# A change to a kernel

A Trainium2 kernel in raw Bass. Each change is traced through the code before it is run; then its result is given, and at the end why.

## The inputs

From the reference program:

~~~python
D_MODEL = 1024
BATCH = 1
SEQ = 128
DEPTH = 2
DEC_BATCH = 1
DEC_SEQ = 512
PAST_LEN = 128
GRID_W = 64
EPS = 1e-6
CONV_W = 512
CONV_K = 3
GLA_HEADS = 4
GLA_DK = 128
GLA_DV = 128
GLA_QK_W = GLA_HEADS * GLA_DK
GLA_W = GLA_HEADS * GLA_DV
GLA_RANK = 16
GLA_TAU = 16.0
GLA_CHUNK = 64
ATT_HEADS = 8
ATT_KV_HEADS = 2
ATT_GROUP = ATT_HEADS // ATT_KV_HEADS
HEAD_DIM = 64
ATT_W = ATT_HEADS * HEAD_DIM
KV_W = ATT_KV_HEADS * HEAD_DIM
WINDOW = 128
BLOCK = 128
ROPE_THETA = 10000.0
N_BRANCH = 3
BRANCH_W = 512
N_EXPERT_GROUPS = 4
EXPERTS_PER_GROUP = 4
N_EXPERTS = N_EXPERT_GROUPS * EXPERTS_PER_GROUP
TOP_K = 2
D_EXPERT = 256
SPLITS = (CONV_W, CONV_W, CONV_W, GLA_QK_W, GLA_QK_W, GLA_W, GLA_W, GLA_RANK, GLA_RANK, ATT_W, KV_W, KV_W, D_MODEL, D_MODEL, D_MODEL)
N_IN = sum(SPLITS)
NEG_INF = -1e30
kernel_name = "hybrid_diffusion_prefix_step"
_drawn_inputs = setup_inputs
def setup_inputs(seed: int = 0) -> dict:
    key = jax.random.key(seed)
    ks = jax.random.split(key, 27)
    D = D_MODEL
    def nrm(i, shape, scale):
        return jax.random.normal(ks[i], shape, jnp.float32) * scale
    return {
        "x_prompt": nrm(0, (BATCH, SEQ, D), 1.0),
        "x_sample": nrm(1, (DEC_BATCH, DEC_SEQ, D), 1.0),
        "state_gla": nrm(2, (DEC_BATCH, DEPTH, 2, GLA_HEADS, GLA_DK, GLA_DV), 0.5),
        "cache_k": nrm(3, (DEC_BATCH, DEPTH, PAST_LEN, ATT_KV_HEADS, HEAD_DIM), 1.0),
        "cache_v": nrm(4, (DEC_BATCH, DEPTH, PAST_LEN, ATT_KV_HEADS, HEAD_DIM), 1.0),
        "c": nrm(5, (DEC_BATCH, D), 1.0),
        "c_ctx": nrm(6, (D,), 1.0),
        "w_ada": nrm(7, (DEPTH, D, 6 * D), 0.5 * D ** -0.5),
        "b_ada": nrm(8, (DEPTH, 6 * D), 0.02),
        "norm1_g": 1.0 + nrm(9, (DEPTH, D), 0.02),
        "norm2_g": 1.0 + nrm(10, (DEPTH, D), 0.02),
        "w_in": nrm(11, (DEPTH, D, N_IN), D ** -0.5),
        "conv_w": nrm(12, (DEPTH, CONV_K, CONV_W), CONV_K ** -0.5),
        "gla_w_gate": nrm(13, (DEPTH, 2, GLA_RANK, GLA_QK_W), GLA_RANK ** -0.5),
        "gla_b_gate": 1.0 + nrm(14, (DEPTH, 2, GLA_QK_W), 0.5),
        "gla_norm_g": 1.0 + nrm(15, (DEPTH, GLA_W), 0.02),
        "attn_sink": nrm(16, (DEPTH, ATT_HEADS), 0.5),
        "w_branch": nrm(17, (DEPTH, N_BRANCH, BRANCH_W, D), BRANCH_W ** -0.5),
        "w_out": nrm(18, (DEPTH, D, D), D ** -0.5),
        "w_route_group": nrm(19, (DEPTH, D, N_EXPERT_GROUPS), D ** -0.5),
        "b_route_group": nrm(20, (DEPTH, N_EXPERT_GROUPS), 0.01),
        "w_route_expert": nrm(21, (DEPTH, D, N_EXPERTS), D ** -0.5),
        "b_route_expert": nrm(22, (DEPTH, N_EXPERTS), 0.01),
        "w_exp_gate": nrm(23, (DEPTH, N_EXPERTS, D, D_EXPERT), D ** -0.5),
        "w_exp_up": nrm(24, (DEPTH, N_EXPERTS, D, D_EXPERT), D ** -0.5),
        "w_exp_down": nrm(25, (DEPTH, N_EXPERTS, D_EXPERT, D), D_EXPERT ** -0.5),
        "final_norm_g": 1.0 + nrm(26, (D,), 0.02),
    }
def setup_inputs(seed=0):
    import zlib
    import numpy as np
    out = dict(_drawn_inputs(seed))
    spreads = {}
    factors = {'state_gla': 8.0,
     'cache_k': 3.459,
     'cache_v': 3.142,
     'norm2_g': 3.519,
     'gla_norm_g': 5.393,
     'attn_sink': 8.0,
     'b_route_group': 8.0,
     'b_route_expert': 8.0,
     'final_norm_g': 2.796}
    for name, (base, spread) in spreads.items():
        noise = np.random.default_rng([zlib.crc32(name.encode()), seed]).standard_normal(out[name].shape)
        drawn = base * np.exp(spread * noise) if base else spread * noise
        out[name] = jnp.asarray(drawn.astype(out[name].dtype))
    for name, factor in factors.items():
        out[name] = (out[name] * factor).astype(out[name].dtype)
    return out
~~~

## The kernel

This version passes the check below. Parts that the changes do not touch are left out, as marked.

~~~python
from contextlib import ExitStack
import numpy as np
import concourse.bass as bass
import concourse.mybir as mybir
F32 = mybir.dt.float32
F32R = mybir.dt.float32r
I32 = mybir.dt.int32
BF16 = mybir.dt.bfloat16
U32 = mybir.dt.uint32
ALU = mybir.AluOpType
ACT = mybir.ActivationFunctionType
AX = mybir.AxisListType
P = 128
DEPTH, D = 2, 1024
KC = D // P
SAMPLE, PROMPT = 512, 128
TOK = SAMPLE + PROMPT
TILES = TOK // P
PT = TILES - 1
GRID_W = 64
EPS = 1e-6
CONV_W, CONV_K = 512, 3
HEADS, DK, DV, CHUNK = 4, 128, 128, 64
NCH = TOK // CHUNK
HT = TOK // 2
SCH = SAMPLE // CHUNK
RANK, TAU = 16, 16.0
AH, KVH, HD = 8, 2, 64
BR_W = 512
NG, EPG = 4, 4
NE = NG * EPG
FE = 256
SLOTS = P
BIG = 1e30
SET = 1
SPLITS = (CONV_W, CONV_W, CONV_W, HEADS * DK, HEADS * DK, HEADS * DV, HEADS * DV, RANK, RANK, AH * HD, KVH * HD, KVH * HD, D, D, D)
(C_AB, C_AC, C_AH, C_GQ, C_GK, C_GV, C_GR, C_LF, C_LB, C_TQ, C_TK, C_TV, C_MA, C_MB, C_MC) = [
    sum(SPLITS[:i]) for i in range(len(SPLITS))]
ADA_BLOCKS = 6
ADA = ADA_BLOCKS * KC
U_V, U_R, U_TV, U_LR, U_GLA = 0, 4, 8, 9, 10
U_K = U_GLA + 2 * HEADS
U_Q = U_K + KVH
U_CONV = U_Q + AH // 2
U_M = U_CONV + 3 * CONV_W // P
U_OUT = U_M + 6 * KC
UNITS = U_OUT + 8
RAW, SPL = 6, 3
EXU = 12
ONEHOTS = 8
ROUND_UNITS = NE // 2 * EXU
CONST = {}
# ... lines 53 to 57 left out
CONST_RES = _at
# ... lines 59 to 61 left out
CONST_COLS = _at
def shape_constants():
    t = np.zeros((P, CONST_COLS), np.float32)
    def put(name, v):
        a, n = CONST[name]
        t[:, a:a + n] = v
# ... lines 68 to 98 left out
def ds(a, n):
    return bass.ds(a, n)
def build(nc, a, out_yp, out_ys, out_st, out_ck, out_cv):
    with ExitStack() as ctx:
        ctx.enter_context(nc.allow_non_contiguous_dma(reason="small vectors, one element per partition"))
        sems = []
        def sem(name):
            sems.append(ctx.enter_context(nc.semaphore(name)))
            return sems[-1]
        def gather_sem(name):
            return ctx.enter_context(nc.semaphore(name))
        s_start = ctx.enter_context(nc.semaphore("semaphores_set"))
        base = [(nc.sbuf_base + 63) // 64 * 64]
        def at(name, shape, dt, offset):
            return nc.alloc_sbuf_tensor_at(name, shape, dt, offset=offset)
        def room(nbytes):
            o = base[0]
            base[0] += (nbytes + 31) // 32 * 32
            return o
        def own(name, shape, dt=F32):
            return at(name, shape, dt, room((2 if dt == BF16 else 4) * int(np.prod(shape[1:]))))
        ROW = 4 * TOK
# ... lines 121 to 124 left out
        o_m = room(5 * ROW)
        raw = own("raw", [P, RAW, 1024])
        w_hi = own("w_hi", [P, SPL, 1024], F32R)
        w_lo = own("w_lo", [P, SPL, 1024], F32R)
        con = own("con", [P, CONST_RES])
        condT = own("condT", [P, KC, 2])
        conv_w = own("conv_w", [P, CONV_W // P, CONV_K])
        b_gate = own("b_gate", [P, 2, HEADS])
        sink = own("sink", [P, AH])
        w_rt = own("w_rt", [P, KC, NG + NE])
        b_rt = own("b_rt", [P, NG + NE])
        small = own("small", [P, 64])
        tri_b = own("tri_b", [P, 2 * P], BF16)
        tok_b = own("tok_b", [P, TILES, 2], BF16)
        info = own("info", [P, 2 * DEPTH + 2], I32)
        assert base[0] <= nc.sbuf_usable_end, (base[0], nc.sbuf_usable_end)
        def C(name):
            c, n = CONST[name]
            return con[:, c:c + n]
# ... lines 144 to 171 left out
        E_ = at("E_", [P, 2, TOK], F32, o_yhi + 2 * ROW)
        En = at("En", [P, 2, TOK], F32, o_yhi + 8 * ROW)
        attm = at("attm", [P, 2, TILES, P], F32, o_yhi + 10 * ROW)
        NST = 12
# ... lines 176 to 183 left out
        ckd = at("ckd", [P, KVH, 2, HD], F32, o_m + 10752)
        s_sb = at("s_sb", [P, 2, TILES, 4 * P], F32, o_w + 20480 + 2560 - 23040)
        tv_end = o_w + 9 * ROW
        KCOLS = P + TOK
# ... lines 188 to 213 left out
        def rt(name, shape, dt=F32):
            o = _rt[0]
            _rt[0] += (4 * int(np.prod(shape[1:])) + 31) // 32 * 32
            assert _rt[0] <= o_m + 5 * ROW
            return at(name, shape, dt, o)
# ... lines 219 to 252 left out
        cr = rt("cr", [P, 1])
        crf = rt("crf", [P, 2])
        sidx = rt("sidx", [P, NE], I32)
        stok = rt("stok", [P, NE])
        ss, sd, rstd = small[:, 0:5], small[:, 5:10], small[:, 10:15]
        g_ss, g_ln, g_rs = small[:, 15:20], small[:, 20:25], small[:, 25:30]
        a_mx, a_nm, a_rs, a_es, a_rd = (small[:, 30 + 5 * i:35 + 5 * i] for i in range(5))
        ps = ctx.enter_context(nc.psum_tensor("ps", [P, 8, 512], F32))
        psf = ps[:, :, :].rearrange("p b c -> p (b c)")
        def pair(i, n=TOK, m=P):
            return psf[0:m, 1024 * i:1024 * i + n]
        def two(i, m=P):
            return ps[0:m, 2 * i:2 * i + 2, 0:HT]
        def in_two(ap):
            return ap.rearrange("p (a n) -> p a n", a=2)
        mod_d = nc.dram_tensor("mod_scratch", (ADA_BLOCKS, 2, D), F32, kind="Internal").ap()
        x_d = nc.dram_tensor("x_scratch", (TOK, D), F32, kind="Internal").ap()
        h2_d = nc.dram_tensor("h2_scratch", (TOK, D), F32, kind="Internal").ap()
        ye_d = nc.dram_tensor("expert_scratch", (NE * SLOTS, D), F32, kind="Internal").ap()
        s_held = {e.engine: sem(f"held_{i}") for i, e in enumerate((nc.sync, nc.gpsimd, nc.scalar, nc.vector, nc.tensor))}
        s_x0 = sem("x_cond_loaded")
        s_out_tile = sem("projected_tile")
        s_const, s_init, s_cond = sem("consts_loaded"), sem("init_done"), sem("cond_ready")
        s_raw = [sem(f"raw_loaded{i}") for i in range(RAW)]
        s_rawx = [sem(f"raw_expert_loaded{i}") for i in range(RAW)]
        s_lay, s_lay2, s_lay3 = sem("layer_rows_loaded"), sem("layer_consts_loaded"), sem("gla_consts_loaded")
        s_ada, s_mrow = sem("ada_unit_used"), sem("mod_row_ready")
# ... lines 280 to 289 left out
        s_st0 = [sem(f"state_loaded{i}") for i in range(2)]
        s_y = sem("y_ready")
        s_kraw, s_rot, s_rope, s_kt, s_kc, s_qc = (sem(n) for n in (
            "attn_raw_copied", "attn_rotated", "attn_roped", "attn_keys_turned", "attn_keys_copied", "attn_prompt_copied"))
        s_sc, s_sce, s_nm, s_ex, s_p, s_pt, s_pte, s_ao = (sem(n) for n in (
            "attn_scores", "attn_scores_taken", "attn_max", "attn_exp", "attn_probs", "attn_probs_turned", "attn_pT_copied", "attn_out"))
        s_cc, s_cu, s_cy = sem("conv_c_copied"), sem("conv_u_ready"), sem("conv_y_taken")
# ... lines 297 to 319 left out
        def u_cols(u):
            if u == U_LR:
                return KC * 2 * RANK
            if U_M <= u < U_OUT and (u - U_M) % 2 == 1:
                return 4 * P
            return 1024
        def set_semaphores(eng, i):
            for s in sems[i::5]:
                eng.sem_inc(s, SET)
            eng.drain()
            eng.sem_inc(s_start, 1)
            eng.wait_ge(s_start, 5)
            hold(eng)
        def hold(eng):
            eng.sem_inc(s_held[eng.engine])
        def rounds_before(eng, l):
            hold(eng)
            return eng.value_load(info[0:1, ds(l * 2, 1)], min_val=0, max_val=5 * DEPTH)
        def rounds_now(eng, l):
            return eng.value_load(info[0:1, ds(l * 2 + 1, 1)], min_val=1, max_val=5)
        def span(b):
            if b == PT:
                return P, 2 * P
            return (P if b == 0 else 0), (3 * P if b == PT - 1 else 4 * P)
        def tiles_of(t):
            return (TILES + 1) // 2 if t % 2 == 0 else TILES // 2
        def h_tiles(b):
            return {3: (0, 1), 4: (2, 3), 5: (4,)}.get(b, ())
        def ktiles(b):
            lo_, hi_ = span(b)
            return (hi_ - lo_) // P
        @block.sync
        def _(sp):
# ... lines 353 to 357 left out
            def feature_unit(l, u, col, width=P):
                slot = u % RAW
                dst = raw[:, slot, 0:KC * width].rearrange("p (k n) -> p k n", k=KC)
                return sp.dma_start(dst, w_in_u[:, ds(l * KC, KC), col:col + width])
            def token_unit(l, u, j, src, col):
                dst = raw[:, u % RAW, :].rearrange("p (k n) -> p k n", k=2)
                return sp.dma_start(dst, src[:, ds(l * KC + 2 * j, 2), col:col + 512])
            def free_slot(l, u):
                if u < RAW:
                    sp.wait_ge(s_ada, SET + l * ADA + ADA - RAW + u + 1)
                else:
                    sp.wait_ge(s_split, SET + l * UNITS + u - RAW + 1)
            with sp.Fori(0, DEPTH) as l:
# ... lines 371 to 376 left out
                for u in range(ADA):
# ... lines 378 to 383 left out
                    if u == 5:
# ... lines 385 to 400 left out
                        for j in range(CONV_K):
                            sp.dma_start(conv_w[:, :, j], a["conv_w"].rearrange("l j (c p) -> p (l j) c", p=P)[
                                :, ds(l * CONV_K + j, 1), :]).then_inc(s_lay2, 16)
                        sp.dma_start(sink[:, :], a["attn_sink"][ds(l, 1), :].broadcast_to([P, AH])).then_inc(s_lay2, 16)
                        sp.dma_start(w_rt[:, :, 0:NG], a["w_route_group"].rearrange("l (k p) n -> p (l k) n", p=P)[
                            :, ds(l * KC, KC), :]).then_inc(s_lay2, 16)
# ... lines 407 to 481 left out
        def raw_value(l, u):
            slot = u % RAW
            fills = ADA // RAW
            per_layer = fills + sum(1 + (U_K <= v < U_Q) for v in range(UNITS) if v % RAW == slot)
            here = fills + sum(1 + (U_K <= v < U_Q) for v in range(u + 1) if v % RAW == slot)
            return l * (16 * per_layer) + 16 * here
        @block.gpsimd
        def _(pool):
            set_semaphores(pool, 1)
            nc.gpsimd.memset(info[:, :], 0).then_inc(s_init, 1)
            def split(l, u, value=None, cols=None):
                slot, ring = u % RAW, u % SPL
                n = u_cols(u) if cols is None else cols
                pool.wait_ge(s_raw[slot], SET + (raw_value(l, u) if value is None else value[0]))
                if value is None:
                    if u >= SPL:
                        pool.wait_ge(s_used, SET + l * UNITS + u - SPL + 1)
                else:
                    pool.wait_ge(s_used, SET + value[1])
                hold(pool)
                nc.gpsimd.tensor_copy(w_hi[:, ring, 0:n], raw[:, slot, 0:n])
                pool.drain()
                nc.gpsimd.tensor_tensor(w_lo[:, ring, 0:n], raw[:, slot, 0:n], w_hi[:, ring, 0:n].bitcast(F32),
                                        ALU.subtract).then_inc(s_split, 1)
            with pool.Fori(0, DEPTH) as l:
                done = None
                pool.wait_ge(s_done, SET + l)
                for u in range(U_M):
                    split(l, u)
                hold(pool)
                with pool.Fori(0, KC) as n:
                    for j in range(6):
                        split(l, U_M + j, (raw_value(l, U_M + j) + n * 16, l * UNITS + U_M + n * 6 + j - SPL + 1),
                              u_cols(U_M + j))
                for u in range(U_OUT, UNITS):
                    split(l, u)
                pool.wait_ge(s_info, SET + l + 1)
                done = rounds_before(pool, l)
                now = rounds_now(pool, l)
                for i in range(2):
                    pool.wait_ge(s_h2s[i], SET + 16 * tiles_of(i) * (l + 1))
                hold(pool)
                with pool.Fori(0, now) as r:
                    g = done + r
                    pool.wait_ge(r_slots, SET + 2 * g + 2)
                    for e in range(NE):
                        if e >= 2:
                            pool.wait_ge(r_T, SET + g * NE + e - 1)
                        else:
                            pool.wait_ge(r_T, SET + g * NE)
                        hold(pool)
                        nc.gpsimd.indirect_dma_start(
                            out=xg[:, e % 2, :], out_offset=None, in_=h2_d,
                            in_offset=bass.IndirectOffsetOnAxis(ap=sidx[:, e:e + 1].bitcast(U32), axis=0)).then_inc(r_xg[e % 2], 16)
                    for i in range(2):
                        pool.wait_ge(r_ys[i], SET + (g + 1) * (16 * NE // 2))
                    for t in range(TILES):
                        if t >= 2:
                            pool.wait_ge(r_added, SET + g * TILES + t - 1)
                        for k in range(2):
                            hold(pool)
                            nc.gpsimd.indirect_dma_start(
                                out=yg[:, t % 2, k, :], out_offset=None, in_=ye_d,
                                in_offset=bass.IndirectOffsetOnAxis(ap=pos[:, k, t:t + 1].bitcast(U32), axis=0)).then_inc(s_yg[t % 2], 16)
        @block.scalar
        def _(act):
            set_semaphores(act, 2)
            A = nc.scalar.activation
            xs = a["x_sample"].rearrange("b (t p) d -> p (b t) d", p=P)
            act.dma_start(x[:, 0:PT, :], xs).then_inc(s_x0, 16)
            act.dma_start(x[:, PT, :], a["x_prompt"][0]).then_inc(s_x0, 16)
            for g, c in ((0, a["c"][0, :]), (1, a["c_ctx"])):
                for k in range(KC):
                    act.dma_start(condT[:, k, g:g + 1], c[k * P:(k + 1) * P].rearrange("(p o) -> p o", o=1)).then_inc(s_x0, 16)
            act.wait_ge(s_const, SET + 32)
            act.wait_ge(s_x0, SET + 16 * (2 + 2 * KC))
            A(condT[:, :, :], condT[:, :, :], ACT.Silu).then_inc(s_cond, 1)
            def roots(l, which):
                for t in range(TILES):
                    act.drain()
                    if which == 1:
                        act.wait_ge(s_x1, SET + l * 2 * TILES + TILES + t + 1)
                    A(junk[:, :], x[:, t, :], ACT.Square, accum_out=ss[:, t:t + 1])
                act.drain()
                A(sd, ss, ACT.Sqrt, bias=eps, scale=1.0 / D).then_inc(s_sd, 1)
            with act.Fori(0, DEPTH) as l:
                act.wait_ge(s_done, SET + l)
                act.dma_start(x_d.rearrange("(t p) d -> p t d", p=P), x[:, :, :]).then_inc(s_xsav, 16)
                roots(l, 0)
                for b in range(ADA_BLOCKS):
                    act.wait_ge(s_mrow, SET + l * ADA_BLOCKS + b + 1)
                    act.dma_start(mod_d[b], mrow[:, b % 2, :]).then_inc(s_mst[b % 2], 16)
# ... lines 574 to 599 left out
                def q_k(h):
                    act.wait_ge(s_used, SET + l * UNITS + U_GLA + 2 * h + 1)
                    act.wait_ge(s_gin, SET + 2 * (l * HEADS + max(h - 1, 0)))
                    A(in_two(qs[h % 2][:, :]), two(3), ACT.Copy, scale=float(DK) ** -0.5).then_inc(s_gqk, 1)
                    act.wait_ge(s_used, SET + l * UNITS + U_GLA + 2 * h + 2)
                    nc.scalar.copy(in_two(ks[h % 2][:, :]), two(2)).then_inc(s_gqk, 1)
                for h in range(HEADS):
# ... lines 607 to 612 left out
                    for d in range(2):
                        act.wait_ge(s_gzb, SET + hh * 2 + d + 1)
                        A(sp_[:, d, :], zb[:, d, :], ACT.Abs)
                        act.drain()
                        A(sp_[:, d, :], sp_[:, d, :], ACT.Exp, scale=-1.0)
                        act.drain()
                        A(sp_[:, d, :], sp_[:, d, :], ACT.Ln, bias=one).then_inc(s_gsp, 1)
                    for d in range(2):
                        act.wait_ge(s_gcb, SET + hh * 2 + d + 1)
                        A(E_[:, d, :], cb[:, d, :], ACT.Exp, scale=1.0 / TAU)
                        A(En[:, d, :], cb[:, d, :], ACT.Exp, scale=-1.0 / TAU).then_inc(s_gE, 1)
                    q_k(h)
                    for d in range(2):
# ... lines 626 to 632 left out
                    act.wait_ge(s_gss, SET + hh + 1)
                    A(g_ln, g_ss, ACT.Ln, bias=eps, scale=1.0 / DV)
                    act.drain()
                    A(g_rs, g_ln, ACT.Exp, scale=-0.5).then_inc(s_grs, 1)
                for kv in range(KVH):
                    j = l * (KVH + 4) + kv
                    act.drain()
                    act.wait_ge(s_y, SET + l * 12 + HEADS)
                    act.wait_ge(s_used, SET + l * UNITS + U_K + kv + 1)
                    act.wait_ge(s_rope, SET + j)
# ... lines 643 to 650 left out
                act.dma_start(out_ck[0, ds(l, 1)].rearrange("l p k d -> p (l k d)"), kout[:, :, :]).then_inc(s_out, 16)
                def q_chunk(c):
                    j = l * (KVH + 4) + KVH + c
                    act.drain()
                    act.wait_ge(s_used, SET + l * UNITS + U_Q + c + 1)
                    act.wait_ge(s_rope, SET + j)
                    nc.scalar.copy(in_two(qraw[:, :]), two(0)).then_inc(s_kraw, 1)
                    act.drain()
                    if c >= 2:
                        act.wait_ge(s_sc, SET + (l * AH + 2 * (c - 1)) * TILES)
                    nc.scalar.copy(qT[:, c % 2, SAMPLE:], qraw[:, SAMPLE:]).then_inc(s_qc, 1)
                def exps(hd):
                    i, b_ = hd % 2, l * AH + hd
                    act.wait_ge(s_nm, SET + b_ + 1)
                    for b in range(TILES):
                        lo_, hi_ = span(b)
                        A(s_sb[:, i, b, lo_:hi_], s_sb[:, i, b, lo_:hi_], ACT.Exp, bias=a_nm[:, b:b + 1], accum_out=a_rs[:, b:b + 1])
                    A(a_es, a_nm, ACT.Exp, bias=sink[:, hd:hd + 1]).then_inc(s_ex, 1)
                def probs_copy(hd):
                    b_ = l * AH + hd
                    for b in range(TILES):
                        n = ktiles(b) * P
                        act.drain()
                        act.wait_ge(s_pt, SET + b_ * TILES + b + 1)
                        nc.scalar.copy(pT[:, b % 2, 0:n], ps[:, 2 + b % 2, 0:n]).then_inc(s_pte, 1)
                q_chunk(0)
                for hd in range(AH + 1):
                    if hd < AH:
                        exps(hd)
                        if hd % 2 == 0 and hd < AH - 2:
                            q_chunk(hd // 2 + 1)
                    if hd >= 1:
                        probs_copy(hd - 1)
                for f in range(4):
                    act.drain()
                    act.wait_ge(s_y, SET + l * 12 + HEADS + 4)
                    act.wait_ge(s_used, SET + l * UNITS + U_CONV + 3 * f + 1)
                    act.wait_ge(s_cu, SET + l * 4 + f)
                    nc.scalar.copy(in_two(csb[:, :]), two((3 * f) % 4)).then_inc(s_cc, 1)
                hold(act)
                with act.Fori(0, KC) as n:
                    for i in range(3):
                        act.drain()
                        act.wait_ge(s_used, SET + l * UNITS + U_M + n * 6 + 2 * i + 1)
                        if i == 0:
                            act.wait_ge(s_y, SET + (l + 1) * 12)
                        act.wait_ge(s_zm, SET + (l * KC + n) * 3)
                        A(in_two(sg[:, i, :]), two((2 * i) % 4), ACT.Sigmoid).then_inc(s_sig, 1)
# ... lines 699 to 715 left out
                act.wait_ge(s_gx, SET + l + 1)
                A(gex[:, :, :], gex[:, :, :], ACT.Exp)
                A(e21[:, :, :], e21[:, :, :], ACT.Exp).then_inc(s_gxe, 1)
                act.wait_ge(s_info, SET + l + 1)
                done = rounds_before(act, l)
                now = rounds_now(act, l)
                hold(act)
                with act.Fori(0, now) as r:
                    act.wait_ge(r_added, SET + (done + r) * TILES)
                    def expert_pair(ep, first, last):
                        g = (done + r) * (NE // 2) + ep
                        def half(j):
                            slot, ring = j % RAW, j % SPL
                            act.drain()
                            act.wait_ge(s_rawx[slot], SET + g * 64 + 32 * (j // RAW) + 32)
                            act.wait_ge(r_used, SET + g * EXU + j + 1)
                            nc.scalar.copy(w_hi[:, ring, :], raw[:, slot, :]).then_inc(r_hi, 1)
                        def turned_rows(i):
                            act.wait_ge(r_T, SET + g * 2 + i + 1)
                            nc.scalar.copy(xT_hi[:, i % 2, :, :], pair(0, 1024).rearrange("p (k n) -> p k n", k=KC)).then_inc(r_Thi, 1)
                        def result(i):
                            act.wait_ge(r_used, SET + SPL + g * EXU + 6 * (i + 1))
                            act.wait_ge(r_ys[i % 2], SET + (g + i // 2) * 16)
                            nc.scalar.copy(yo[:, i % 2, :], pair(1, 1024)).then_inc(r_yo, 1)
                            act.wait_ge(r_yo, SET + g * 2 + i + 1)
                            act.dma_start(ye_d[ds((ep * 2 + i) * SLOTS, SLOTS), :], yo[:, i % 2, :]).then_inc(r_ys[i % 2], 16)
                        for i in range(2):
                            if first and i == 0:
                                turned_rows(0)
                            for q in range(3):
                                half(6 * i + q)
                            if not (first and i == 0):
                                result(i - 1)
                            for q in range(3, 6):
                                half(6 * i + q)
                            act.wait_ge(r_used, SET + SPL + g * EXU + 6 * i + 4)
                            A(hg[:, i, :], ps[:, 4 + i, 0:FE], ACT.Silu).then_inc(r_hg, 1)
                            if not (last and i == 1):
                                turned_rows(i + 1)
                        if last:
# ... lines 756 to 761 left out
            for t in range(TILES):
                act.drain()
                act.wait_ge(s_done, SET + DEPTH)
                A(junk[:, :], x[:, t, :], ACT.Square, accum_out=ss[:, t:t + 1])
            act.drain()
            A(sd, ss, ACT.Sqrt, bias=eps, scale=1.0 / D).then_inc(s_fsd, 1)
        @block.vector
        def _(dve):
            dve.sem_inc(r_lo, RAW)
            set_semaphores(dve, 3)
            V = nc.vector
            gl = lambda t: 0 if t < PT else 1
            def norm_tile(l, which, t, k):
                if t >= 2:
                    dve.wait_ge(s_hps, SET + (l * 2 + which) * TILES + t - 1)
                    if which:
                        dve.wait_ge(s_h2s[t % 2], SET + 16 * (l * tiles_of(t) + t // 2))
                V.scalar_tensor_tensor(hbuf[:, t % 2, :], x[:, t, :], rstd[:, t:t + 1], modA[:, gl(t), :], ALU.mult, ALU.mult)
                dve.drain()
                V.tensor_tensor(hbuf[:, t % 2, :], hbuf[:, t % 2, :], modB[:, gl(t), :], ALU.add).then_inc(s_h, 1)
            dve.wait_ge(s_const, SET + 32)
            dve.wait_ge(s_x0, SET + 16 * (2 + 2 * KC))
            V.tensor_copy(tri_b[:, :], tri_in[:, :])
            V.tensor_copy(tok_b[:, :, :], C("tokid").rearrange("p (t i) -> p t i", i=2))
            with dve.Fori(0, DEPTH) as l:
                def hT_low(t):
                    dve.wait_ge(s_hhi, SET + l * TILES + t + 1)
                    V.tensor_tensor(hT_lo[:, :, t * P:(t + 1) * P], pair(2 + t % 2, 1024).rearrange("p (k n) -> p k n", k=KC),
                                    hT_hi[:, :, t * P:(t + 1) * P].bitcast(F32), ALU.subtract).then_inc(s_hT, 1)
# ... lines 791 to 821 left out
                def biased(h, d):
                    dve.drain()
                    dve.wait_ge(s_gz, SET + (l * HEADS + h) * 2 + d + 1)
                    V.tensor_scalar(in_two(zb[:, d, :]), two(d), b_gate[:, d, h:h + 1], None, ALU.add).then_inc(s_gzb, 1)
                biased(0, 0)
                biased(0, 1)
                for h in range(HEADS):
# ... lines 829 to 881 left out
                    dve.drain()
                    V.tensor_tensor(yT_lo[:, 4 + h, :], pair(2), yT_hi[:, 4 + h, :].bitcast(F32), ALU.subtract).then_inc(s_y, 1)
                dve.drain()
                for i in range(2):
                    V.memset(s_sb[:, i, 0, 0:P], -BIG)
                    V.memset(s_sb[:, i, PT - 1, 3 * P:], -BIG)
                    V.memset(s_sb[:, i, PT, 0:P], -BIG)
                    V.memset(s_sb[:, i, PT, 2 * P:], -BIG)
                def rope(j, dst):
                    dve.drain()
                    dve.wait_ge(s_kraw, SET + l * (KVH + 4) + j + 1)
                    V.tensor_tensor(rt1[:, :], qraw[:, 0:SAMPLE], cossin[:, 0, :], ALU.mult)
                    dve.wait_ge(s_rot, SET + l * (KVH + 4) + j + 1)
                    V.tensor_tensor(rt2[:, :], ps[:, 4, :], cossin[:, 1, :], ALU.mult)
                    dve.drain()
                    V.tensor_tensor(dst, rt1[:, :], rt2[:, :], ALU.add).then_inc(s_rope, 1)
# ... lines 898 to 900 left out
                def scores(hd):
                    i, b_ = hd % 2, l * AH + hd
                    if hd >= 2:
                        dve.wait_ge(s_pt, SET + (b_ - 1) * TILES)
                    for b in range(TILES):
                        lo_, hi_ = span(b)
                        dve.wait_ge(s_sc, SET + b_ * TILES + b + 1)
                        V.scalar_tensor_tensor(s_sb[:, i, b, lo_:hi_], ps[:, 5 + b % 2, lo_:hi_], float(HD) ** -0.5, strip[:, lo_:hi_],
                                               ALU.mult, ALU.add).then_inc(s_sce, 1)
                    dve.drain()
                    V.tensor_reduce(a_mx, s_sb[:, i, :, :], AX.X, ALU.max)
                    dve.drain()
                    V.tensor_scalar(a_nm, a_mx, sink[:, hd:hd + 1], -1.0, ALU.max, ALU.mult).then_inc(s_nm, 1)
                def normalise(hd):
                    i = hd % 2
                    dve.wait_ge(s_ex, SET + l * AH + hd + 1)
                    V.tensor_tensor(a_rd, a_rs, a_es, ALU.add)
                    dve.drain()
                    V.reciprocal(a_rd, a_rd)
                    dve.drain()
                    for b in range(TILES):
                        lo_, hi_ = span(b)
                        ins = V.tensor_scalar(s_sb[:, i, b, lo_:hi_], s_sb[:, i, b, lo_:hi_], a_rd[:, b:b + 1], None, ALU.mult)
                    ins.then_inc(s_p, 1)
                def take_y(c):
                    dve.wait_ge(s_ao, SET + l * 4 + c + 1)
                    dve.wait_ge(s_sto, SET + 16 * 2 * HEADS * (l + 1))
                    V.tensor_copy(yT_hi[:, 8 + c, 0:SAMPLE], ps[:, 7, :])
                    V.tensor_copy(yT_hi[:, 8 + c, SAMPLE:], ps[:, 1, 384:512])
                    dve.drain()
                    V.tensor_tensor(yT_lo[:, 8 + c, 0:SAMPLE], ps[:, 7, :], yT_hi[:, 8 + c, 0:SAMPLE].bitcast(F32), ALU.subtract)
                    V.tensor_tensor(yT_lo[:, 8 + c, SAMPLE:], ps[:, 1, 384:512], yT_hi[:, 8 + c, SAMPLE:].bitcast(F32), ALU.subtract).then_inc(s_y, 1)
                for hd in range(AH + 1):
                    if hd < AH:
                        scores(hd)
                        normalise(hd)
                    if hd % 2 == 0 and hd >= 2:
                        take_y(hd // 2 - 1)
                    if hd % 2 == 0 and hd < AH - 2:
                        rope(3 + hd // 2, qT[:, (hd // 2 + 1) % 2, 0:SAMPLE])
                dve.drain()
                for z in (0, SAMPLE + 1, SAMPLE + 2, TOK + 3):
                    V.memset(upad[:, z:z + 1], 0.0)
                for f in range(4):
                    dve.drain()
                    dve.wait_ge(s_cc, SET + l * 4 + f + 1)
                    dve.wait_ge(s_used, SET + l * UNITS + U_CONV + 3 * f + 2)
# ... lines 948 to 965 left out
                    dve.drain()
                    V.tensor_tensor(yT_lo[:, f, :], yf[:, :], yT_hi[:, f, :].bitcast(F32), ALU.subtract).then_inc(s_y, 1)
                hold(dve)
                with dve.Fori(0, KC) as n:
# ... lines 970 to 1007 left out
                def bc(ap, n):
                    return ap.broadcast_to([P, TILES, n])
                def tt(o, i0, i1, op):
                    V.tensor_tensor(o, i0, i1, op)
                    dve.drain()
                def first_best(oh, scores_, mx, eq, pk, top):
                    V.tensor_reduce(mx[:, :, 0], scores_, AX.X, ALU.max)
                    dve.drain()
                    tt(eq[:, :, :], scores_, bc(mx[:, :, :], NG), ALU.is_equal)
                    tt(pk[:, :, :], eq[:, :, :], C("prio").rearrange("p (o n) -> p o n", o=1).broadcast_to([P, TILES, NG]), ALU.mult)
                    V.tensor_reduce(top[:, :, 0], pk[:, :, :], AX.X, ALU.max)
                    dve.drain()
                    tt(oh[:, :, :], pk[:, :, :], bc(top[:, :, :], NG), ALU.is_equal)
# ... lines 1021 to 1099 left out
                        def low(j):
                            slot, ring = j % RAW, j % SPL
                            dve.drain()
                            dve.wait_ge(r_hi, SET + g * EXU + j + 1)
                            V.tensor_tensor(w_lo[:, ring, :], raw[:, slot, :], w_hi[:, ring, :].bitcast(F32), ALU.subtract).then_inc(r_lo, 1)
                        def turned_rows(i):
                            dve.drain()
                            dve.wait_ge(r_Thi, SET + g * 2 + i + 1)
                            V.tensor_tensor(xT_lo[:, i % 2, :, :], pair(0, 1024).rearrange("p (k n) -> p k n", k=KC),
                                            xT_hi[:, i % 2, :, :].bitcast(F32), ALU.subtract).then_inc(r_Tlo, 1)
# ... lines 1110 to 1149 left out
        def _(pe):
# ... lines 1151 to 1154 left out
            def passes(ring):
                return ((w_hi[:, ring, :], 0), (w_hi[:, ring, :], 1), (w_lo[:, ring, :], 0))
            def feature(l, u, b, act_pair, value=None, k0=0, nk=KC, m=P, chunk0=0):
                ring = u % SPL
                pe.wait_ge(s_split, SET + (l * UNITS + u + 1 if value is None else value))
                for k in range(nk):
                    for i, (w, h) in enumerate(passes(ring)):
                        for c in range(2):
                            ins = mm(ps[0:m, 2 * b + c, 0:HT], w[:, k * m:(k + 1) * m], act_pair[h][:, chunk0 + k, HT * c:HT * (c + 1)],
                                     start=(k == 0 and i == 0), stop=(k == nk - 1 and i == 2))
                ins.then_inc(s_used, 1)
# ... lines 1166 to 1181 left out
            with pe.Fori(0, DEPTH) as l:
# ... lines 1183 to 1221 left out
                def gate_logits(h):
                    for d in range(2):
                        for c in range(2):
                            ins = mm(ps[:, 2 * d + c, 0:HT], w_gate[:, d, h * DK:(h + 1) * DK], lrT[:, HT * c:HT * (c + 1)], start=True, stop=True)
                        ins.then_inc(s_gz, 1)
                gate_logits(0)
                feature(l, U_GLA + 1, 2, hT)
                for h in range(HEADS):
# ... lines 1230 to 1275 left out
                    if h + 1 < HEADS:
                        feature(l, U_GLA + 2 * h + 2, 3, hT)
                        pe.wait_ge(s_y, SET + l * 12 + h + 1)
                        feature(l, U_GLA + 2 * h + 3, 2, hT)
                for kv in range(KVH):
# ... lines 1281 to 1283 left out
                    if kv == 0:
                        pe.wait_ge(s_y, SET + l * 12 + HEADS)
                    pe.wait_ge(s_kraw, SET + j + 1)
                    pe.wait_ge(s_rope, SET + j)
# ... lines 1288 to 1290 left out
                    tr(ps[:, 5, P:2 * P], qraw[:, SAMPLE:], ident).then_inc(s_kt, 1)
                def q_chunk(c):
                    j = l * (KVH + 4) + KVH + c
                    pe.wait_ge(s_kraw, SET + j)
                    feature(l, U_Q + c, 0, hT)
                    pe.wait_ge(s_kraw, SET + j + 1)
                    pe.wait_ge(s_rope, SET + j)
                    mm(ps[:, 4, :], rot, qraw[:, 0:SAMPLE], start=True, stop=True).then_inc(s_rot, 1)
                def scores(hd):
                    c, o, kv, b_ = hd // 2, HD * (hd % 2), hd // 4, l * AH + hd
                    if hd == 0:
                        pe.wait_ge(s_kc, SET + (l + 1) * KVH)
                    if hd % 2 == 0:
                        pe.wait_ge(s_rope, SET + l * (KVH + 4) + KVH + c + 1)
                        pe.wait_ge(s_qc, SET + l * 4 + c + 1)
                    rows = slice(o, o + HD)
                    for b in range(TILES):
                        n = b_ * TILES + b
                        if b >= 2:
                            pe.wait_ge(s_sce, SET + n - 1)
                        else:
                            pe.wait_ge(s_sce, SET + b_ * TILES)
                        q = qT[rows, c % 2, b * P:(b + 1) * P]
                        dst = ps[:, 5 + b % 2, :]
                        own_ = P + b * P
                        if b == PT:
                            ins = mm(dst[:, P:2 * P], q, kT[rows, kv, own_:own_ + P], start=True, stop=True)
                        else:
                            if b == 0:
                                mm(dst[:, P:2 * P], q, kT[rows, kv, own_:own_ + P], start=True, stop=True)
                            else:
                                mm(dst[:, 0:2 * P], q, kT[rows, kv, own_ - P:own_ + P], start=True, stop=True)
                            ins = mm(dst[:, 2 * P:3 * P], q, kT[rows, kv, 0:P], start=True, stop=True)
                            if b < PT - 1:
                                ins = mm(dst[:, 3 * P:4 * P], q, kT[rows, kv, own_ + P:own_ + 2 * P], start=True, stop=True)
                        ins.then_inc(s_sc, 1)
                def values(hd):
                    c, o, kv, b_ = hd // 2, HD * (hd % 2), hd // 4, l * AH + hd
                    pe.wait_ge(s_p, SET + b_ + 1)
                    if hd % 2 == 0:
                        pe.wait_ge(s_y, SET + l * 12 + HEADS + c)
                    def turn(b):
                        n = b_ * TILES + b
                        lo_, hi_ = span(b)
                        pe.wait_ge(s_pte, SET + (n - 1 if b >= 2 else b_ * TILES))
                        for i in range(ktiles(b)):
                            ins = tr(ps[:, 2 + b % 2, i * P:(i + 1) * P], s_sb[:, hd % 2, b, lo_ + i * P:lo_ + (i + 1) * P], ident)
                        ins.then_inc(s_pt, 1)
                    def weigh(b):
                        pe.wait_ge(s_pte, SET + b_ * TILES + b + 1)
                        vals = [tv[:, PT, :]] if b == PT else (
                            ([tv[:, b - 1, :]] if b > 0 else []) + [tv[:, b, :], cv[:, :]] + ([tv[:, b + 1, :]] if b < PT - 1 else []))
                        dst = ps[o:o + HD, 1, 384:512] if b == PT else ps[o:o + HD, 7, b * P:(b + 1) * P]
                        for i, v in enumerate(vals):
                            ins = mm(dst, v[:, kv * HD:(kv + 1) * HD], pT[:, b % 2, i * P:(i + 1) * P], start=(i == 0), stop=(i == len(vals) - 1))
                        return ins
                    for b in range(TILES + 1):
                        if b < TILES:
                            turn(b)
                        if b >= 1:
                            ins = weigh(b - 1)
                    if hd % 2:
                        ins.then_inc(s_ao, 1)
                q_chunk(0)
                for hd in range(AH + 1):
                    if hd < AH:
                        scores(hd)
                        if hd % 2 == 0 and hd < AH - 2:
                            q_chunk(hd // 2 + 1)
                    if hd >= 1:
                        values(hd - 1)
                pe.wait_ge(s_y, SET + l * 12 + HEADS + 4)
                for f in range(4):
                    for i in range(3):
                        n = 3 * f + i
                        if n >= 4:
                            fo, io = divmod(n - 4, 3)
                            pe.wait_ge((s_cc, s_cu, s_cy)[io], SET + l * 4 + fo + 1)
                        feature(l, U_CONV + n, n % 4, hT)
                pe.wait_ge(s_cy, SET + (l + 1) * 4)
                pe.wait_ge(s_y, SET + (l + 1) * 12)
                hold(pe)
                with pe.Fori(0, KC) as n:
# ... lines 1374 to 1425 left out
                        def unit(j):
                            pe.wait_ge(r_lo, SET + RAW + g * EXU + j + 1)
                            return passes(j % SPL)
                        def turn_rows(i):
                            pe.wait_ge(r_xg[i % 2], (g + i // 2 + 1) * 16)
                            pe.wait_ge(r_Tlo, SET + g * 2 + i)
                            for k in range(KC):
                                ins = tr(psf[:, k * P:(k + 1) * P], xg[:, i % 2, k * P:(k + 1) * P], ident)
                            ins.then_inc(r_T, 1)
# ... lines 1435 to 1464 left out
_INS = ["x_prompt", "x_sample", "state_gla", "cache_k", "cache_v", "c", "c_ctx", "w_ada", "b_ada", "norm1_g", "norm2_g",
        "w_in", "conv_w", "gla_w_gate", "gla_b_gate", "gla_norm_g", "attn_sink", "w_branch", "w_out", "w_route_group",
        "b_route_group", "w_route_expert", "b_route_expert", "w_exp_gate", "w_exp_up", "w_exp_down", "final_norm_g"]
_OUTS = [("y_prompt", (1, PROMPT, D)), ("y_sample", (1, SAMPLE, D)), ("new_state_gla", (1, DEPTH, 2, HEADS, DK, DV)),
         ("new_cache_k", (1, DEPTH, PROMPT, KVH, HD)), ("new_cache_v", (1, DEPTH, PROMPT, KVH, HD))]
def kernel(**inputs):
    import concourse.bacc as bacc
    from concourse.bass_utils import run_bass_kernel_spmd
    nc = bacc.Bacc("TRN2", target_bir_lowering=False, num_devices=1)
    arrays = {n: np.ascontiguousarray(inputs[n]) for n in _INS}
    arrays["table"] = shape_constants()
    arrays["zeros"] = np.zeros((RANK, HEADS * DK), np.float32)
    ins = {n: nc.dram_tensor(f"in_{n}", v.shape, F32, kind="ExternalInput").ap() for n, v in arrays.items()}
    outs = [nc.dram_tensor(f"out_{n}", s, F32, kind="ExternalOutput").ap() for n, s in _OUTS]
    build(nc, ins, *outs)
    r = run_bass_kernel_spmd(nc, [{f"in_{n}": v for n, v in arrays.items()}], core_ids=[0])
    return tuple(r.results[0][f"out_{n}"] for n, _ in _OUTS)
~~~

## The check

Each version is built for the chip and then run in the instruction-level simulator with its race detector on. The run must end, and the outputs must be finite and agree with the reference within bounds. A version can fail by a data race, a semaphore race, a deadlock, NaN or inf, wrong values, a read of memory that it has not written, or a refusal by the build. The simulator fills memory that was never written with NaN and refuses most reads of bytes that still belong to an earlier tile.

## Change 1, to the kernel above

~~~diff
--- before.py
+++ after.py
@@ -133,7 +133,7 @@
         sink = own("sink", [P, AH])
         w_rt = own("w_rt", [P, KC, NG + NE])
         b_rt = own("b_rt", [P, NG + NE])
-        small = own("small", [P, 64])
+        small = own("small", [P, 80])
         tri_b = own("tri_b", [P, 2 * P], BF16)
         tok_b = own("tok_b", [P, TILES, 2], BF16)
         info = own("info", [P, 2 * DEPTH + 2], I32)
@@ -256,7 +256,8 @@
         stok = rt("stok", [P, NE])
         ss, sd, rstd = small[:, 0:5], small[:, 5:10], small[:, 10:15]
         g_ss, g_ln, g_rs = small[:, 15:20], small[:, 20:25], small[:, 25:30]
-        a_mx, a_nm, a_rs, a_es, a_rd = (small[:, 30 + 5 * i:35 + 5 * i] for i in range(5))
+        a_mx, a_rd = small[:, 30:35], small[:, 35:40]
+        a_nm, a_rs, a_es = ([small[:, 40 + 10 * i + 5 * j:45 + 10 * i + 5 * j] for j in range(2)] for i in range(3))
         ps = ctx.enter_context(nc.psum_tensor("ps", [P, 8, 512], F32))
         psf = ps[:, :, :].rearrange("p b c -> p (b c)")
         def pair(i, n=TOK, m=P):
@@ -270,7 +271,7 @@
         h2_d = nc.dram_tensor("h2_scratch", (TOK, D), F32, kind="Internal").ap()
         ye_d = nc.dram_tensor("expert_scratch", (NE * SLOTS, D), F32, kind="Internal").ap()
         s_held = {e.engine: sem(f"held_{i}") for i, e in enumerate((nc.sync, nc.gpsimd, nc.scalar, nc.vector, nc.tensor))}
-        s_x0 = sem("x_cond_loaded")
+        s_x0, s_c0 = sem("x_loaded_first"), sem("cond_loaded")
         s_out_tile = sem("projected_tile")
         s_const, s_init, s_cond = sem("consts_loaded"), sem("init_done"), sem("cond_ready")
         s_raw = [sem(f"raw_loaded{i}") for i in range(RAW)]
@@ -547,14 +548,14 @@
         def _(act):
             set_semaphores(act, 2)
             A = nc.scalar.activation
+            for g, c in ((0, a["c"][0, :]), (1, a["c_ctx"])):
+                for k in range(KC):
+                    act.dma_start(condT[:, k, g:g + 1], c[k * P:(k + 1) * P].rearrange("(p o) -> p o", o=1)).then_inc(s_c0, 16)
             xs = a["x_sample"].rearrange("b (t p) d -> p (b t) d", p=P)
             act.dma_start(x[:, 0:PT, :], xs).then_inc(s_x0, 16)
             act.dma_start(x[:, PT, :], a["x_prompt"][0]).then_inc(s_x0, 16)
-            for g, c in ((0, a["c"][0, :]), (1, a["c_ctx"])):
-                for k in range(KC):
-                    act.dma_start(condT[:, k, g:g + 1], c[k * P:(k + 1) * P].rearrange("(p o) -> p o", o=1)).then_inc(s_x0, 16)
             act.wait_ge(s_const, SET + 32)
-            act.wait_ge(s_x0, SET + 16 * (2 + 2 * KC))
+            act.wait_ge(s_c0, SET + 16 * 2 * KC)
             A(condT[:, :, :], condT[:, :, :], ACT.Silu).then_inc(s_cond, 1)
             def roots(l, which):
                 for t in range(TILES):
@@ -564,6 +565,8 @@
                     A(junk[:, :], x[:, t, :], ACT.Square, accum_out=ss[:, t:t + 1])
                 act.drain()
                 A(sd, ss, ACT.Sqrt, bias=eps, scale=1.0 / D).then_inc(s_sd, 1)
+            act.wait_ge(s_x0, SET + 32)
+            act.drain()
             with act.Fori(0, DEPTH) as l:
                 act.wait_ge(s_done, SET + l)
                 act.dma_start(x_d.rearrange("(t p) d -> p t d", p=P), x[:, :, :]).then_inc(s_xsav, 16)
@@ -664,8 +667,8 @@
                     act.wait_ge(s_nm, SET + b_ + 1)
                     for b in range(TILES):
                         lo_, hi_ = span(b)
-                        A(s_sb[:, i, b, lo_:hi_], s_sb[:, i, b, lo_:hi_], ACT.Exp, bias=a_nm[:, b:b + 1], accum_out=a_rs[:, b:b + 1])
-                    A(a_es, a_nm, ACT.Exp, bias=sink[:, hd:hd + 1]).then_inc(s_ex, 1)
+                        A(s_sb[:, i, b, lo_:hi_], s_sb[:, i, b, lo_:hi_], ACT.Exp, bias=a_nm[i][:, b:b + 1], accum_out=a_rs[i][:, b:b + 1])
+                    A(a_es[i], a_nm[i], ACT.Exp, bias=sink[:, hd:hd + 1]).then_inc(s_ex, 1)
                 def probs_copy(hd):
                     b_ = l * AH + hd
                     for b in range(TILES):
@@ -674,13 +677,13 @@
                         act.wait_ge(s_pt, SET + b_ * TILES + b + 1)
                         nc.scalar.copy(pT[:, b % 2, 0:n], ps[:, 2 + b % 2, 0:n]).then_inc(s_pte, 1)
                 q_chunk(0)
-                for hd in range(AH + 1):
-                    if hd < AH:
-                        exps(hd)
-                        if hd % 2 == 0 and hd < AH - 2:
-                            q_chunk(hd // 2 + 1)
-                    if hd >= 1:
-                        probs_copy(hd - 1)
+                exps(0)
+                for hd in range(AH):
+                    if hd % 2 == 0 and hd < AH - 2:
+                        q_chunk(hd // 2 + 1)
+                    probs_copy(hd)
+                    if hd + 1 < AH:
+                        exps(hd + 1)
                 for f in range(4):
                     act.drain()
                     act.wait_ge(s_y, SET + l * 12 + HEADS + 4)
@@ -780,7 +783,7 @@
                 dve.drain()
                 V.tensor_tensor(hbuf[:, t % 2, :], hbuf[:, t % 2, :], modB[:, gl(t), :], ALU.add).then_inc(s_h, 1)
             dve.wait_ge(s_const, SET + 32)
-            dve.wait_ge(s_x0, SET + 16 * (2 + 2 * KC))
+            dve.wait_ge(s_x0, SET + 32)
             V.tensor_copy(tri_b[:, :], tri_in[:, :])
             V.tensor_copy(tok_b[:, :, :], C("tokid").rearrange("p (t i) -> p t i", i=2))
             with dve.Fori(0, DEPTH) as l:
@@ -907,14 +910,16 @@
                         dve.wait_ge(s_sc, SET + b_ * TILES + b + 1)
                         V.scalar_tensor_tensor(s_sb[:, i, b, lo_:hi_], ps[:, 5 + b % 2, lo_:hi_], float(HD) ** -0.5, strip[:, lo_:hi_],
                                                ALU.mult, ALU.add).then_inc(s_sce, 1)
+                def maxima(hd):
+                    i = hd % 2
                     dve.drain()
                     V.tensor_reduce(a_mx, s_sb[:, i, :, :], AX.X, ALU.max)
                     dve.drain()
-                    V.tensor_scalar(a_nm, a_mx, sink[:, hd:hd + 1], -1.0, ALU.max, ALU.mult).then_inc(s_nm, 1)
+                    V.tensor_scalar(a_nm[i], a_mx, sink[:, hd:hd + 1], -1.0, ALU.max, ALU.mult).then_inc(s_nm, 1)
                 def normalise(hd):
                     i = hd % 2
                     dve.wait_ge(s_ex, SET + l * AH + hd + 1)
-                    V.tensor_tensor(a_rd, a_rs, a_es, ALU.add)
+                    V.tensor_tensor(a_rd, a_rs[i], a_es[i], ALU.add)
                     dve.drain()
                     V.reciprocal(a_rd, a_rd)
                     dve.drain()
@@ -930,14 +935,19 @@
                     dve.drain()
                     V.tensor_tensor(yT_lo[:, 8 + c, 0:SAMPLE], ps[:, 7, :], yT_hi[:, 8 + c, 0:SAMPLE].bitcast(F32), ALU.subtract)
                     V.tensor_tensor(yT_lo[:, 8 + c, SAMPLE:], ps[:, 1, 384:512], yT_hi[:, 8 + c, SAMPLE:].bitcast(F32), ALU.subtract).then_inc(s_y, 1)
-                for hd in range(AH + 1):
-                    if hd < AH:
-                        scores(hd)
-                        normalise(hd)
+                scores(0)
+                maxima(0)
+                for hd in range(AH):
+                    if hd + 1 < AH:
+                        scores(hd + 1)
+                    normalise(hd)
                     if hd % 2 == 0 and hd >= 2:
                         take_y(hd // 2 - 1)
                     if hd % 2 == 0 and hd < AH - 2:
                         rope(3 + hd // 2, qT[:, (hd // 2 + 1) % 2, 0:SAMPLE])
+                    if hd + 1 < AH:
+                        maxima(hd + 1)
+                take_y(AH // 2 - 1)
                 dve.drain()
                 for z in (0, SAMPLE + 1, SAMPLE + 2, TOK + 3):
                     V.memset(upad[:, z:z + 1], 0.0)
@@ -1327,8 +1337,6 @@
                 def values(hd):
                     c, o, kv, b_ = hd // 2, HD * (hd % 2), hd // 4, l * AH + hd
                     pe.wait_ge(s_p, SET + b_ + 1)
-                    if hd % 2 == 0:
-                        pe.wait_ge(s_y, SET + l * 12 + HEADS + c)
                     def turn(b):
                         n = b_ * TILES + b
                         lo_, hi_ = span(b)
@@ -1348,17 +1356,19 @@
                         if b < TILES:
                             turn(b)
                         if b >= 1:
+                            if hd % 2 == 0 and b == 1:
+                                pe.wait_ge(s_y, SET + l * 12 + HEADS + c)
                             ins = weigh(b - 1)
                     if hd % 2:
                         ins.then_inc(s_ao, 1)
                 q_chunk(0)
-                for hd in range(AH + 1):
-                    if hd < AH:
-                        scores(hd)
-                        if hd % 2 == 0 and hd < AH - 2:
-                            q_chunk(hd // 2 + 1)
-                    if hd >= 1:
-                        values(hd - 1)
+                scores(0)
+                for hd in range(AH):
+                    if hd + 1 < AH:
+                        scores(hd + 1)
+                    if hd % 2 == 0 and hd < AH - 2:
+                        q_chunk(hd // 2 + 1)
+                    values(hd)
                 pe.wait_ge(s_y, SET + l * 12 + HEADS + 4)
                 for f in range(4):
                     for i in range(3):
~~~

### Trace

1. The diff, hunk by hunk.
- `small` grows from 64 to 80 columns. `a_nm`, `a_rs`, `a_es` become pairs indexed by `hd % 2`.
- `s_x0` splits into `s_x0` (x loads) and `s_c0` (condT loads).
- ACT issues the condT DMAs first, waits `s_c0` for Silu, and waits `s_x0` at SET+32 before the layer loop.
- ACT `exps` uses the `[i]` buffers. The ACT loop becomes exps(0), then q_chunk, probs_copy(hd), exps(hd+1).
- The DVE start wait on `s_x0` becomes SET+32.
- DVE `maxima` splits out of `scores`. The loop becomes scores(hd+1), normalise(hd), take_y, rope, maxima(hd+1), with a final take_y(3).
- The PE `s_y` wait moves from the head of `values` to just before weigh(0).
- The PE loop becomes scores(0), then scores(hd+1), q_chunk, values(hd).

2. Layout of `small`. `a_mx` 30:35, `a_rd` 35:40, `a_nm` 40:45 and 45:50, `a_rs` 50:55 and 55:60, `a_es` 60:65 and 65:70. All are disjoint and within 80. Growth is 64 bytes per partition.

3. Start-up. 16 condT DMAs at 16 each give 256 = `16 * 2 * KC`, the full count, on `s_c0`. Two x DMAs give SET+32, also the full count, waited by both ACT and DVE. `s_c0` comes from `sem`, so `set_semaphores` raises it to SET. Any other waiter on `s_x0` would sit in lines left out.

4. Engine orders for l = 0 (C = q_chunk, S = scores, M = maxima, N = normalise, E = exps, V = values, Pc = probs_copy).
- PE: C0 S0 S1 C1 V0 S2 V1 S3 C2 V2 S4 V3 S5 C3 V4 S6 V5 S7 V6 V7.
- DVE: S0 M0 S1 N0 rope3 M1 S2 N1 M2 S3 N2 Y0 rope4 M3 S4 N3 M4 S5 N4 Y1 rope5 M5 S6 N5 M6 S7 N6 Y2 M7 N7 Y3.
- ACT: C0 E0 C1 Pc0 E1 Pc1 E2 C2 Pc2 E3 Pc3 E4 C3 Pc4 E5 Pc5 E6 Pc6 E7 Pc7.

5. Do the waits form a cycle?
- ACT E0 needs M0. ACT C1 needs PE C1's feature, after S1, which needs DVE's S1 evacuations; DVE S1 has no `s_pt` wait. N0 needs E0, which precedes C1.
- rope3 needs `s_kraw` and `s_rot` from C1, both available. V0 needs N0, and Pc0 follows ACT C1.
- PE S2 needs `s_rope` at SET+4, which is rope3. DVE S2 waits `s_pt` at SET+5, the turns of V0, which precede PE S2.
- E1 needs M1, which follows rope3. V1 needs N1, after DVE S2, which needs PE S2, placed before V1.
- DVE S3 waits `s_pt` SET+10 from V1, before PE S3.
- ACT C2 waits `s_sc` at SET+(2*(2-1))*5 = SET+10, already met.
- weigh(0) of V2 waits `s_y` HEADS+1, from Y0, which needs `s_ao` from V1 and follows N2. turn(0) and turn(1) precede it and need only `s_pte` from Pc1.
- Last trip: V6 needs Y2, after N6. V7 needs N7, from E7, from M7 after Y2. Pc6 precedes E7 and needs all of V6's turns, which need Y2 only. No cycle.

6. The moved `s_y` wait. The turns write banks 2 and 3, guarded by `s_pte`. weigh writes bank 7 and `ps[o:o + HD, 1, 384:512]`, which take_y reads, and the wait still precedes the first weigh. For hd = 0 the turns no longer wait `s_y` HEADS, but the kv loop already holds `pe.wait_ge(s_y, SET + l * 12 + HEADS)`.

7. Bank 1 is shared. `feature(l, U_Q + c, 0, hT)` writes `ps[0:m, 2 * b + c, 0:HT]`, banks 0 and 1, columns 0:320, all 128 partitions. take_y reads `ps[:, 1, 384:512]` on DVE. Can PE C2 run while Y0 reads? PE C2 follows S3, which waits at b = 4 on `s_sce` n-1 = SET+18, meaning DVE has evacuated three tiles of head 3. Y0 comes after S3 and N2 on DVE; N2 waits E2. PE C2's feature waits only `s_kraw` and `s_split`. Nothing holds Y0 behind the feature: Y0 waits `s_ao` (V1, before C2) and `s_sto`. Nothing holds the feature behind Y0 either.

8. Is that pair new? In the old code PE ran S2 C2 V1, and Y0 waited `s_ao` from V1, issued after C2's matmuls. The Trainium skill's PSUM page states that matmuls complete in program order, so the feature was finished first. In the old code C3 followed V2, which waited Y0, and preceded V3, which releases Y1. The new order puts V1 before C2 and the `s_y` wait inside V2 after C2, so that ordering is gone.

9. Is there an indirect order? Y0 follows N2, which waits `s_ex` from E2 on ACT. E2 precedes ACT C2 and waits M2, which precedes DVE S3. No link to PE C2. DVE S3's last wait is `s_sc` SET+20, from PE S3, before C2. So 48 matmuls writing banks 0 and 1 are unordered against four DVE instructions, two of which read bank 1 on all quadrants. The same PSUM page states that different columns of one bank and quadrant still collide, with a hardware error and wrong reads. The pair repeats at C3 against Y1.

10. ACT and DVE on bank 1. ACT C2 copies `two(0)`, reading bank 1, after `s_used` and `s_rope` SET+4 (rope3, before Y0). Y0 does not wait for `s_kraw`; rope4 waits for it only afterwards. This read-against-read on one bank is unordered too, and that page counts it as a collision.

11. Accumulation bits. C2's `start=True` clears bank 1's bits but not its data, and no weigh group is open then: the prompt group is one matmul with start and stop. The values of V0 and V1 survive.

12. Remaining buffers.
- `s_sb[i]`: DVE S(hd+1) waits `s_pt` b_*5, the turns of head hd-1, which followed N(hd-1).
- `a_nm[i]`: M(hd+1) follows N(hd), which waited E(hd), so E(hd-1) is done.
- `a_rs[i]`, `a_es[i]`: E(hd+1) waits M(hd+1), which begins with a drain after N(hd-1).
- `a_rd`: the write in N(hd+1) follows the drain in M(hd+1).
- `qT[(hd//2+1)%2]`: rope4 overwrites slot 0 after DVE saw `s_sc` for head 3, so S1 has finished reading.
- `qraw`: ACT C2 follows E2 and Pc1, ordered after PE's rot of C1 through `s_rope`.

13. Forecast. Counts agree and no deadlock appears. The first fault is bank 1: PE's q_chunk(2) writes, and ACT's copy reads, with no semaphore against take_y(0)'s reads of the same bank. The columns are disjoint, so the finding rests on conflicts being judged by bank. A data race of the PSUM bank kind is expected.

Verdict before the run: it fails with a data race (chance of passing: 22 in 100).

### Result

The version failed with a data race.

~~~text
PsumBankConflict: PSUM bank conflict (core 0): DVE READ(ps) and the earlier PE WRITE(ps) both use PSUM bank 1, partitions 0-31, and nothing orders them: the earlier instruction is PE instruction #1578 and engine DVE is only synchronized with PE instructions through #1552.
Prior Instruction I-7657 :  PE Matmult out=[dt.float32@ps_set+512:[[4096, 128], [1, 320]]] in=[dt.float32r@hT_hi_64_set+2880:[[5120, 128], [1, 320]], dt.float32r@w_hi_50_set+1536:[[3072, 128], [1, 128]]] start_tensor_calc=False stop_tensor_calc=False tile_size=(128, 128) tile_position=(0, 0) 
Current Instruction I-4442 : DVE TensorCopy out=[dt.float32r@yT_hi_66_set+5632:[[7680, 128], [1, 128]]] in=[dt.float32@ps_set+896:[[4096, 128], [1, 128]]] 
~~~

## Trying a fix

Steps 7 to 9 found it: PE #1578, I-7657, is `q_chunk`'s feature writing bank 1, columns 0:320; DVE's I-4442 is `take_y` reading offset 896, column 384, synchronized only through #1552. PE must wait for the preceding `take_y` before the feature, at chunks 2 and 3.

~~~diff
--- before.py
+++ after.py
@@ -1303,4 +1303,6 @@
                     j = l * (KVH + 4) + KVH + c
                     pe.wait_ge(s_kraw, SET + j)
+                    if c >= 2:
+                        pe.wait_ge(s_y, SET + l * 12 + HEADS + c - 1)
                     feature(l, U_Q + c, 0, hT)
                     pe.wait_ge(s_kraw, SET + j + 1)
~~~

Chunk 2 now follows Y0 and chunk 3 follows Y1; ACT's copies of `two(0)` follow the feature through `s_used`, so they are ordered too. No cycle appears: Y0 needs V1, S3 and E2, Y1 needs V3, S5 and E4, all ahead of the waiting chunk, and the ropes that need the chunk come later. The counts reuse `s_y`. The remaining risk is a second conflict that stayed hidden behind the first, or something in a left-out line. Chance of passing: 87 in 100.

The patched version passed the check.

The run confirms the added wait and shows no second fault; the patched version was not run on a chip. It cures the fault and gives up overlap of chunks 2 and 3 with the normalising and `take_y` before them. The cause's "must" is too strong: `take_y` waiting on `s_kraw` for the chunk would order the pair the other way. The wait before `weigh(0)` is now redundant at heads 2 and 4, not 6.

## Why change 1 failed

The rule is in the Trainium skill, "PSUM — Partial Sum Buffer": two engines that access one bank and quadrant at the same time collide even at disjoint columns. On a chip an overlap raises `PSUM_COLLISION` and the reader mostly gets wrong data. Before the change, `s_ao` covered the pair only because PE issued `q_chunk(2)` ahead of `values(1)`; no wait was written for the pair itself.

The trace in hindsight. The forecast was right. Steps 7 and 9 decided it, and step 8 named the lost order; 48 matmuls (8·3·2) and two bank 1 reads recount correctly.

Step 5 says "only" twice too strongly. V2's turns also wait `s_p` from N2, and V6's turns 2 to 4 also wait `s_pte` from Pc6's earlier copies. Neither wait closes a cycle.

Step 10's ACT-against-DVE pair was not reported; the patched version orders it, as ACT's copy waits `s_used` from the feature, now behind `take_y`. Step 3 (other waiters on `s_x0`) and step 7 (what raises `s_sto`) rested partly on left-out lines.

To carry over. When loops are reordered across engines, list every user of each PSUM bank, disjoint columns included, and check that each pair on different engines that shares a bank and quadrant is still ordered, directly or through a chain of waits. An order that came only from the producer's place in PE's program can vanish without any wait being deleted.
